# A change to a kernel

A Trainium2 kernel in Tile. Each change is traced through the code before it is run; then its result is given, and at the end why.

## The inputs

From the reference program:

~~~python
D_MODEL = 1024
BATCH = 1
SEQ = 512
DEPTH = 2
GRID_W = 64
CTX_LEN = 256
D_MIX = D_MODEL
ML_HEADS = 4
ML_DH = 64
ML_W = ML_HEADS * ML_DH
ML_CHUNK = 64
ML_CONV = 3
ML_M_INIT = -1e30
ML_COLS = 4 * ML_W + 4 * ML_HEADS
RW_HEADS = 6
RW_DH = 64
RW_W = RW_HEADS * RW_DH
RW_W_LORA = 64
RW_A_LORA = 64
RW_G_LORA = 128
RW_DECAY_SCALE = math.exp(-0.5)
RW_GN_EPS = 64e-5
RW_COLS = 3 * RW_W + 2 * RW_W_LORA + 2 * RW_A_LORA + RW_G_LORA
MLA_HEADS = 6
MLA_NOPE = 64
MLA_ROPE = 32
MLA_V = 64
MLA_Q_RANK = 384
MLA_KV_RANK = 256
MLA_W = MLA_HEADS * MLA_V
MLA_Q_BLOCK = 128
MLA_COLS = MLA_Q_RANK + MLA_KV_RANK + MLA_ROPE
MLA_SCALE = (MLA_NOPE + MLA_ROPE) ** -0.5
ROPE_AXIS_FREQS = MLA_ROPE // 4
ROPE_THETA = 10000.0
N_IN = ML_COLS + RW_COLS + MLA_COLS
PEER_HEADS = 8
PEER_NKEYS = 128
PEER_EXPERTS = PEER_NKEYS * PEER_NKEYS
PEER_DK = 128
PEER_TOPK = 16
PEER_CHUNK = 128
DEEPNORM_ALPHA = (2 * DEPTH) ** 0.25
DEEPNORM_BETA = (8 * DEPTH) ** -0.25
LN_EPS = 1e-6
~~~

The reference program's inputs, by name, type and shape:

~~~text
x: float32 [1, 512, 1024]
c: float32 [1, 1024]
ctx: float32 [1, 256, 1024]
c_ctx: float32 [1024]
w_mod: float32 [2, 1024, 6144]
b_mod: float32 [2, 6144]
w_in: float32 [2, 1024, 3248]
ml_conv_w: float32 [2, 3, 512]
ml_conv_b: float32 [2, 512]
ml_i_bias: float32 [2, 2, 4]
ml_f_bias: float32 [2, 2, 4]
ml_norm_g: float32 [2, 256]
rw_mu: float32 [2, 2, 1536]
rw_w0: float32 [2, 2, 384]
rw_w_up: float32 [2, 2, 64, 384]
rw_a0: float32 [2, 2, 384]
rw_a_up: float32 [2, 2, 64, 384]
rw_g_up: float32 [2, 128, 384]
rw_k_k: float32 [2, 384]
rw_k_a: float32 [2, 384]
rw_r_k: float32 [2, 384]
rw_gn_g: float32 [2, 384]
rw_gn_b: float32 [2, 384]
mla_q_norm_g: float32 [2, 384]
mla_q_up: float32 [2, 384, 576]
mla_kv_norm_g: float32 [2, 256]
mla_kv_up: float32 [2, 256, 768]
w_out: float32 [2, 1024, 1024]
ln_mix_g: float32 [2, 1024]
ln_mix_b: float32 [2, 1024]
peer_w_q: float32 [2, 1024, 2048]
peer_keys: float32 [2, 8, 2, 128, 128]
peer_u: float32 [2, 16384, 1024]
peer_v: float32 [2, 16384, 1024]
ln_ffn_g: float32 [2, 1024]
ln_ffn_b: float32 [2, 1024]
~~~

## The kernel

This version passes the check below. Parts that the changes do not touch are left out, as marked.

~~~python
import math
from contextlib import ExitStack
import numpy as np
# ... lines 4 to 9 stand in the diff
ALU = mybir.AluOpType
AX = mybir.AxisListType
PSUM = bass.MemoryType.PSUM
L = 2
D = 1024
KT = 8
NT = 6
NTOK = 768
CT = 2
ALPHA = (2 * L) ** 0.25
# ... lines 20 to 24 left out
def _consts():
    c = {}
    i128 = np.arange(128)
    c["ident"] = np.eye(128)
    s = (i128 % 64)[:, None]
    t = np.arange(64)[None, :]
    for d, (lt, le) in enumerate(((s < t, s <= t), (s > t, s >= t))):
        c[f"gmask{d}"] = np.concatenate([lt, le], 1)
        g = c[f"gmask{d}"]
        c[f"gpad{d}"] = np.concatenate([g & (i128[:, None] < 64), g & (i128[:, None] >= 64)], 1)
        for b in (1, 2, 4, 8, 16, 32):
            r, q = (i128 % 64)[:, None], np.arange(64)[None, :]
            same = (r // (2 * b)) == (q // (2 * b))
            lo, hi = (r // b) % 2 == 1, (q // b) % 2 == 0
            m = same & ((lo & hi) if d == 0 else (~lo & ~hi))
            c[f"lev{d}_{b}"] = m if b == 1 else np.concatenate([m & (i128[:, None] < 64), m & (i128[:, None] >= 64)], 1)
        r1 = (i128 % 64)[:, None]
        same = (r1 // 2) == (t // 2)
        c[f"levT{d}"] = same & ((s < t) if d == 0 else (s > t))
        q = np.arange(128)[None, :]
# ... lines 45 to 54 stand in the diff
for _k, _v in _C.items():
    _COFF[_k] = (_CW[_group(_k)], _v.shape[1])
    _CW[_group(_k)] += _v.shape[1]
def _rope_tables():
    f = 10000.0 ** (-np.arange(8, dtype=np.float32) / np.float32(8))
    p = np.arange(512)
    ang = np.stack([(p // 64)[:, None] * f, (p % 64)[:, None] * f], 1).astype(np.float32)
    cos = np.ones((32, NTOK), np.float32)
    sin = np.zeros((32, NTOK), np.float32)
    for a in range(2):
        for half in range(2):
            r = slice(a * 16 + half * 8, a * 16 + half * 8 + 8)
            cos[r, 256:] = np.cos(ang[:, a]).T
            sin[r, 256:] = np.sin(ang[:, a]).T * (-1 if half == 0 else 1)
    return cos, sin
def _fm(a, n):
    a = np.asarray(a)
    return np.ascontiguousarray(a.reshape((a.shape[0], n, 128) + a.shape[2:]).swapaxes(1, 2))
def _swap32(a):
    i = np.arange(32)
    return a[..., np.where(i % 16 < 8, i + 8, i - 8)]
def lay(inputs):
# ... lines 77 to 79 left out
    o["c"] = np.ascontiguousarray(np.stack([g["c_ctx"], g["c"][0]], 1).reshape(8, 128, 2).swapaxes(0, 1))
    o["w_mod"] = np.ascontiguousarray(g["w_mod"].reshape(L, 8, 128, 12, 512).transpose(0, 3, 2, 1, 4))
    bm = np.zeros((L, 128, 3, 512), np.float32)
    for q in range(4):
        for st in range(2):
            bm[:, 32 * q + st] = g["b_mod"].reshape(L, 3, 4, 512)[:, :, q]
    o["b_mod"] = bm
    w = g["w_in"]
    gates = w[..., 1024:1040]
    order = [0, 1, 2, 3, 8, 9, 10, 11, 4, 5, 6, 7, 12, 13, 14, 15]
    kr = w[..., 2576 + 640:3248]
    last = np.concatenate([kr, _swap32(kr), gates[..., order], np.zeros((L, D, 48), np.float32)], -1)
    w_fm = np.concatenate([w[..., :512], w[..., 1040:2576], w[..., 2576:2576 + 640], last], -1)
    w_fm = np.concatenate([w_fm, w[..., 512:1024]], -1)
    o["w_in"] = np.ascontiguousarray(w_fm.reshape(L, 8, 128, 26, 128).transpose(0, 3, 2, 1, 4))
    o["cw"] = _fm(g["ml_conv_w"].swapaxes(1, 2), 4)
    o["cb"] = _fm(g["ml_conv_b"], 4)
    gb = np.stack([g["ml_i_bias"].reshape(L, 8), g["ml_f_bias"].reshape(L, 8)], -1)
    o["gb"] = np.zeros((L, 64, 2), np.float32)
# ... lines 99 to 102 left out
    o["w_up"] = np.ascontiguousarray(g["rw_w_up"].reshape(L, 128, 384))
    o["a_up"] = np.ascontiguousarray(g["rw_a_up"].reshape(L, 128, 384))
# ... lines 105 to 109 left out
    o["kvg"] = _fm(g["mla_kv_norm_g"], 2)
    qu = g["mla_q_up"].reshape(L, 384, 6, 96)
    qu = np.concatenate([qu, _swap32(qu[..., 64:])], -1).reshape(L, 384, 768)
    o["q_up"] = _fm(qu, 3)
    ku = g["mla_kv_up"].reshape(L, 256, 6, 128)
    o["k_up"] = _fm(ku[..., :64].reshape(L, 256, 384), 2)
    o["v_up"] = _fm(ku[..., 64:].reshape(L, 256, 384), 2)
    o["w_out"] = _fm(g["w_out"], 8)
    o["lnp"] = np.stack([g["ln_mix_g"], g["ln_mix_b"], g["ln_ffn_g"], g["ln_ffn_b"]], 1)
# ... lines 119 to 124 stand in the diff
    return {k: np.ascontiguousarray(v, dtype=np.float32) for k, v in o.items()}
def _col(j):
    return j * 128 + (2 if j >= CT else 0)
PW = NTOK + 2
TSPANS = ((0, 256), (256, 512))
ORDER = ((0, 1, 2, 3, 4, 5), (1, 0, 5, 4, 3, 2))
class Net:
    def __init__(self, nc, tc, a, out, ctx, probe=None):
        self.nc, self.tc, self.a, self.out, self.ctx = nc, tc, a, out, ctx
# ... lines 134 to 140 stand in the diff
        self.x = [a["x"][t * 128:(t + 1) * 128, :] for t in range(NT)]
    def pool(self, name, bufs, space=None):
        kw = {"space": space} if space is not None else {}
        return self.ctx.enter_context(self.tc.tile_pool(name=name, bufs=bufs, **kw))
    def consts(self, pool, g):
        o = sum(_CW[x] for x in "gmr"[:"gmr".index(g)])
        self.cst[g] = self.t(pool, [128, _CW[g]], "consts_" + g)
        self.nc.sync.dma_start(out=self.cst[g], in_=self.a["consts"][:, o:o + _CW[g]])
# ... lines 149 to 154 stand in the diff
    def t(self, pool, shape, tag, bufs=1, dt=F32):
        self.n += 1
        return pool.tile(shape, dt, name=f"{tag}_{self.n}", tag=tag, bufs=bufs)
    def rsqrt(self, pool, out, v, n, tag):
        nc = self.nc
        i = self.t(pool, [128, n], tag + "i", 2, I32)
        nc.vector.tensor_single_scalar(out=i, in_=v.bitcast(I32), scalar=1, op=ALU.arith_shift_right)
        nc.vector.tensor_scalar(out=out.bitcast(I32), in0=i, scalar1=-1, scalar2=0x5F3759DF, op0=ALU.mult, op1=ALU.add)
        w = self.t(pool, [128, n], tag + "w", 2)
        for _ in range(3):
# ... lines 165 to 167 left out
    def stats(self, pool, x, tag):
        nc = self.nc
        st = self.t(pool, [128, 2, 6], tag + "st", 2)
        for i in range(2):
            nc.vector.bn_stats(out=st[:, i, :], in_=x[:, i * 512:(i + 1) * 512])
        mv = self.t(pool, [128, 2], tag + "mv", 3)
        nc.vector.bn_aggr(out=mv, in_=st)
        v = self.t(pool, [128, 1], tag + "v", 2)
        nc.vector.tensor_scalar_add(out=v, in0=mv[:, 1:2], scalar1=LN_EPS)
        r = self.t(pool, [128, 1], tag + "r", 3)
        self.rsqrt(pool, r, v, 1, tag)
        return mv[:, 0:1], r
    def conditions(self):
        nc, a = self.nc, self.a
        self.mod, self.sc1, self.mrow = {}, {}, {}
        self.silu_c = self.t(self.k, [128, 8, 32], "cvec")
        with self.tc.tile_pool(name="modc", bufs=1) as p:
# ... lines 185 to 189 left out
            nc.scalar.activation(out=th, in_=c2, func=AF.Tanh, scale=0.5)
            nc.vector.tensor_scalar(out=th, in0=th, scalar1=0.5, scalar2=0.5, op0=ALU.mult, op1=ALU.add)
            nc.vector.tensor_mul(out=c[:, :, 0:2], in0=c2, in1=th)
    def modulation(self, p, l, kn, bufs):
        nc, a = self.nc, self.a
        c = self.silu_c
        dr = self.tc.dram_tile([2, 3, 4, 512], F32, name=f"mod_rows{l}")
        m = self.t(self.k, [128, 48, 2], f"mod{l}")
        s1 = self.t(self.k, [128, 48, 2], f"sc1{l}")
        self.mod[l], self.sc1[l], self.mrow[l] = m, s1, dr
        for r in range(3):
            pm = self.bank()
            bm = self.t(p, [128, 512], "bmod", 1)
            nc.sync.dma_start(out=bm, in_=a["b_mod"][l, :, r])
            for k0 in range(0, KT, kn):
                ws = []
                for g in range(4):
                    w = self.t(p, [128, kn, 512], "wmod", bufs)
                    nc.sync.dma_start(out=w, in_=a["w_mod"][l, r * 4 + g, :, k0:k0 + kn])
                    ws.append(w)
                for k in range(kn):
                    for g in range(4):
                        nc.tensor.matmul(pm[32 * g:32 * g + 32, :], lhsT=c[:, k0 + k, :], rhs=ws[g][:, k, :], start=k0 + k == 0, stop=k0 + k == KT - 1)
                    yield
            rows = self.t(p, [128, 512], "mrows", 1)
            nc.vector.tensor_tensor(out=rows, in0=pm, in1=bm, op=ALU.add)
            yield
            pt = self.bank()
            for q in range(4):
                nc.tensor.transpose(pt[:, q * 128:(q + 1) * 128], rows[:, q * 128:(q + 1) * 128], self.ident)
            for g in range(4):
                nc.sync.dma_start(out=dr[:, r, g], in_=rows[32 * g:32 * g + 2, :])
                nc.vector.tensor_copy(out=m[:, r * 16 + g * 4:r * 16 + g * 4 + 4, :],
                                      in_=pt.rearrange("p (q g c) -> p g q c", q=4, g=4)[:, g, :, 0:2])
            yield
        nc.vector.tensor_scalar_add(out=s1, in0=m, scalar1=1.0)
    def gate_rows(self, pool, l, i, s, tag):
        src = self.mrow[l].rearrange("s r g n -> s (r g n)")[s, i * D:(i + 1) * D]
        return self.rows(pool, src, D, tag)
    def rows(self, pool, src, n, tag, bufs=1):
        g = self.t(pool, [128, n], tag, bufs)
        self.nc.sync.dma_start(out=g, in_=src.partition_broadcast(128))
        return g
    def load_x(self, pool, t, tag="xt", bufs=4):
        x = self.t(pool, [128, D], tag, bufs)
        self.nc.sync.dma_start(out=x, in_=self.x[t])
        return x
    def modulate(self, pool, l, i, s, hT, xs=None, c0=None):
        nc = self.nc
        tiles = range(CT) if s == 0 else range(CT, NT)
        w = len(tiles) * 128
        c0 = tiles[0] * 128 if c0 is None else c0
        z = []
        for n, t in enumerate(tiles):
            x = xs[n] if xs else self.load_x(pool, t)
            mean, r = self.stats(pool, x, "md")
            z.append(x)
            nc.vector.tensor_scalar(out=z[n], in0=x, scalar1=mean, scalar2=r, op0=ALU.subtract, op1=ALU.mult)
        for k in range(KT):
            pt = self.bank()
            for n in range(len(tiles)):
                nc.tensor.transpose(pt[:, n * 128:(n + 1) * 128], z[n][:, k * 128:(k + 1) * 128], self.ident)
            sc, sh = self.sc1[l][:, (i + 1) * 8 + k, s:s + 1], self.mod[l][:, i * 8 + k, s:s + 1]
            if k % 2:
                nc.scalar.activation(out=hT[:, k, c0:c0 + w], in_=pt[:, :w], func=AF.Identity, scale=sc, bias=sh)
            else:
                nc.vector.tensor_scalar(out=hT[:, k, c0:c0 + w], in0=pt[:, :w], scalar1=sc, scalar2=sh, op0=ALU.mult, op1=ALU.add)
    def weave(self, *gens):
        live = [[0, n, i, g] for i, (g, n) in enumerate(gens)]
        while live:
            e = min(live, key=lambda z: ((z[0] + 1) / z[1], z[2]))
            e[0] += 1
            if next(e[3], self) is self:
                live.remove(e)
    def flight(self, gens, k, lag):
        gens, live, age = list(gens), [], lag
        while gens or live:
            if gens and len(live) < k and age >= lag:
                live.append(gens.pop(0))
                age = 0
            for g in list(live):
                if next(g, self) is self:
# ... lines 272 to 276 left out
        for name, shape in shapes:
# ... lines 278 to 280 left out
    def sigmoid(self, out, in_, eng=None):
        self.nc.scalar.activation(out=out, in_=in_, func=AF.Tanh, scale=0.5)
        (eng or self.nc.vector).tensor_scalar(out=out, in0=out, scalar1=0.5, scalar2=0.5, op0=ALU.mult, op1=ALU.add)
# ... lines 284 to 287 left out
    def fm(self, ft, ctx=True):
        w = self.win(ft)
        spans = [(c, n, self.bank()) for c, n in TSPANS if c or ctx]
# ... lines 291 to 299 left out
        for c, n, ps in spans:
# ... lines 301 to 303 left out
    def project_mla(self, pw, q, o):
        nc = self.nc
        msc = self.t(pw, [128, NTOK], "csq", 2)
        for c, n, ps in self.fm(21):
# ... lines 308 to 322 left out
        for key, f0, n, g, dim, ctx in (("ckv", 19, 2, "kvg", 256, True), ("cq", 16, 3, "qg", 384, self.need)):
            o[key] = self.t(pw, [128, n, NTOK], key)
            t0 = 0 if ctx else CT
# ... lines 326 to 419 left out
    def mlstm(self, p, o, q):
        nc = self.nc
        S = NTOK
# ... lines 423 to 431 left out
        first = self.t(p, [64, S], "g_first")
# ... lines 433 to 450 left out
        xr = bc
# ... lines 452 to 469 left out
        def unit(t, d):
            need = self.need or t >= CT
# ... lines 472 to 558 left out
        yield from self.flight([unit(t, d) for f, b in zip(ORDER[0], ORDER[1]) for t, d in ((f, 0), (b, 1))], 3, 2)
    def mla(self, p, o):
# ... lines 561 to 581 left out
        sc = self.t(p, [128, NT], "srq")
# ... lines 583 to 585 left out
        def queries(h):
            qT = self.t(p, [96, NTOK], "qT", 2)
            t1 = self.t(p, [128, NTOK], "rt", 2)
            t2 = self.t(p, [128, NTOK], "rt", 2)
            for c, n in TSPANS:
                if c == 0 and not self.need:
                    continue
                cs = slice(c, c + n)
# ... lines 594 to 602 left out
        def unit(h, t):
            spans = TSPANS[:1] if t < CT else TSPANS
# ... lines 605 to 650 left out
    def rwkv(self, p, o, q):
# ... lines 652 to 654 left out
        vt = o["vt"]
# ... lines 656 to 659 left out
        halves = ((0, lo64), (1, hi64))
# ... lines 661 to 667 left out
        first = self.t(p, [128, 384], "p_first")
# ... lines 669 to 687 left out
                nc.tensor.matmul(ps[:, 2 * i:2 * i + 2], lhsT=sq[:, i, :], rhs=self.c("bsel"), start=True, stop=True)
# ... lines 689 to 700 left out
        def unit(j, d):
            need = self.need or j >= CT
# ... lines 703 to 705 left out
            lo, kh = o["lo"], khs[j]
            rows = slice(d * 64, d * 64 + 64)
# ... lines 708 to 728 left out
            A = v4(aq[:, :, 0, :])
# ... lines 730 to 861 left out
            if need:
# ... lines 863 to 871 left out
                last = j in begun
# ... lines 873 to 875 left out
                else:
                    nc.scalar.activation(out=Yv, in_=b6(w[:, :384]), func=AF.Copy)
                yield
            wY, done = self.bank() if need else None, []
            for c in (0, 1) if d == 0 else (1, 0):
# ... lines 881 to 883 left out
                if S0 is not None:
# ... lines 885 to 888 left out
                    if need:
                        done.append(c)
# ... lines 891 to 893 left out
                    for e, r in halves:
                        nc.gpsimd.tensor_tensor(out=tmp[r], in0=S0[r, :, e, :], in1=Hs[r, :, c, :], op=ALU.add)
                    nc.vector.tensor_tensor(out=tmp, in0=tmp, in1=b3(w[:, :192]), op=ALU.add)
                for e, r in halves:
                    nc.vector.tensor_tensor(out=Sn[r, :, e, :], in0=tmp[r], in1=Pe[r, :, c:c + 1].to_broadcast([64, 3, 64]), op=ALU.mult)
                yield
            if not need:
                return
            r = slice(0, 128) if len(done) == 2 else ct_(done[0])
            nc.vector.tensor_tensor(out=Yv[r], in0=Yv[r], in1=b6(wY[r, :384]), op=ALU.add)
            if last:
# ... lines 905 to 911 left out
                for c, r in halves:
                    nc.gpsimd.tensor_tensor(out=bo[r], in0=vt[r, j, :, c, :], in1=bonus[j][r].unsqueeze(2).to_broadcast([64, 6, 64]), op=ALU.mult)
                nc.gpsimd.tensor_tensor(out=z, in0=z, in1=bo, op=ALU.add)
                ps = self.bank()
                nc.tensor.matmul(ps[:, :384], lhsT=o["lo"][:, 2, tk], rhs=q["g_up"], start=True, stop=True)
                nc.vector.tensor_tensor(out=z, in0=z, in1=b6(ps[:, :384]), op=ALU.mult)
                nc.sync.dma_start(out=self.y[j * 128:(j + 1) * 128, 256:640], in_=yR[:, j, :])
        yield from self.flight([unit(t, d) for f, b in zip(ORDER[0], ORDER[1]) for t, d in ((f, 0), (b, 1))], 3, 10)
    def mixer(self, l, need):
        nc, a = self.nc, self.a
        self.l, self.need = l, need
        pool = lambda n, side="left": self.tc.tile_pool(name=f"{n}{l}", bufs=1, side=side)
        o = {}
        self.y = self.tc.dram_tile([NTOK, D], F32, name=f"y{l}")
        with ExitStack() as right:
            with pool("pa") as self.pa:
                self.hT = self.t(self.pa, [128, 8, NTOK], "hT")
                with pool("px") as w:
                    for s in range(2):
                        self.modulate(w, l, 0, s, self.hT)
                with pool("pl") as self.pl:
                    ql = self.param(self.pl, l, ("cw", [128, 4, 3]), ("cb", [128, 4]), ("gb", [64, 2]))
                    ql["mln"] = self.rows(self.pl, a["mln"][l], 256, "p_mln")
                    with pool("at") as w:
# ... lines 936 to 941 left out
                        for _ in self.project_mla(w, q, o):
                            pass
                        self.weave((self.mla(w, o), 84), (self.project_mlstm(self.pl, ql, o), 12))
                    rp = right.enter_context(pool("rp", "right"))
                    qr = self.param(rp, l, ("mu", [128, 12, 2]), ("w0", [128, 3, 2]), ("a0", [128, 3, 2]), ("kv", [128, 3, 3]))
                    with pool("ml") as w:
                        self.consts(w, "m")
                        self.weave((self.mlstm(w, o, ql), 40), (self.project_rwkv(rp, qr, o), 12))
            with pool("rw") as w:
                self.consts(w, "r")
                qr.update(self.param(w, l, ("w_up", [128, 384]), ("a_up", [128, 384]), ("g_up", [128, 384])))
                qr["gng"] = self.rows(w, a["gn"][l, 0], 384, "p_gng")
                qr["gnb"] = self.rows(w, a["gn"][l, 1], 384, "p_gnb")
                for _ in self.rwkv(w, o, qr):
                    pass
    def setup(self):
        nc = self.nc
        self.ones = self.k.tile([128, 1], F32, name="ones")
        nc.vector.memset(self.ones, 1.0)
        self.minit = self.k.tile([64, 1], F32, name="minit")
        nc.vector.memset(self.minit, NEG)
        self.conditions()
        with self.tc.tile_pool(name="mod0", bufs=1) as p:
            for _ in self.modulation(p, 0, 8, 8):
                pass
    def residual(self, p, l, which, s, t, x, z, rows):
        nc = self.nc
        nc.vector.scalar_tensor_tensor(out=x, in0=x, scalar=ALPHA, in1=z, op0=ALU.mult, op1=ALU.add)
        mean, r = self.stats(p, x, "rs")
        nc.vector.tensor_scalar(out=x, in0=x, scalar1=mean, scalar2=r, op0=ALU.subtract, op1=ALU.mult)
        nc.gpsimd.tensor_tensor(out=x, in0=x, in1=rows["g"], op=ALU.mult)
        nc.gpsimd.tensor_tensor(out=x, in0=x, in1=rows["b"], op=ALU.add)
        d = self.tc.dram_tile([128, D], F32, name=f"x_{l}_{which}_{t}")
        nc.sync.dma_start(out=d, in_=x)
        self.x[t] = d
    def project_out(self, p, l, s, w):
        nc, a = self.nc, self.a
        t0 = 0 if s == 0 else CT
        rows = {"g": self.rows(p, a["lnp"][l, 0], D, "lng"), "b": self.rows(p, a["lnp"][l, 1], D, "lnb")}
        gate = self.gate_rows(p, l, 2, s, "gate")
        for t in range(t0, t0 + (2 if s == 0 else 4)):
            x = self.load_x(p, t, bufs=2)
            y = self.t(p, [128, D], "ycat", 2)
            nc.sync.dma_start(out=y, in_=self.y[t * 128:(t + 1) * 128, :])
            yT = self.t(p, [128, 8, 128], "yT", 2)
            for g in range(2):
                ps = self.bank()
                for k in range(4):
                    nc.tensor.transpose(ps[:, k * 128:(k + 1) * 128], y[:, (g * 4 + k) * 128:(g * 4 + k + 1) * 128], self.ident)
                nc.scalar.activation(out=yT[:, g * 4:g * 4 + 4, :], in_=ps.rearrange("p (k n) -> p k n", k=4), func=AF.Copy)
            z = self.t(p, [128, D], "z", 2)
            for g in range(2):
                ps = self.bank()
                cs = slice(g * 512, (g + 1) * 512)
                for k in range(KT):
                    nc.tensor.matmul(ps, lhsT=yT[:, k, :], rhs=w[:, k, cs], start=k == 0, stop=k == KT - 1)
                nc.vector.tensor_tensor(out=z[:, cs], in0=ps, in1=gate[:, cs], op=ALU.mult)
# ... lines 999 to 1071 stand in the diff
        sm = self.t(p, [128, 8], "gsm", 2)
# ... lines 1073 to 1103 stand in the diff
            gs = slice(g * 16, (g + 1) * 16)
# ... lines 1105 to 1110 stand in the diff
                r = rows("v", i)
                if i == 0:
# ... lines 1113 to 1136 stand in the diff
    import concourse.bacc as bacc
    import concourse.tile as tile
    from concourse.bass_utils import run_bass_kernel_spmd
    nc = bacc.Bacc("TRN2", target_bir_lowering=False, num_devices=1)
    arrays = lay(inputs)
    aps = {k: nc.dram_tensor(f"in_{k}", v.shape, F32, kind="ExternalInput").ap() for k, v in arrays.items()}
    out = nc.dram_tensor("out_0", (512, D), F32, kind="ExternalOutput").ap()
    with tile.TileContext(nc) as tc, ExitStack() as ctx:
        Net(nc, tc, aps, out, ctx).run()
    r = run_bass_kernel_spmd(nc, [{f"in_{k}": v for k, v in arrays.items()}], core_ids=[0])
    return r.results[0]["out_0"].reshape(1, 512, D)
~~~

## The check

Each version is built for the chip and then run in the instruction-level simulator with its race detector on. The run must end, and the outputs must be finite and agree with the reference within bounds. A version can fail by a data race, a semaphore race, a deadlock, NaN or inf, wrong values, a read of memory that it has not written, or a refusal by the build. The simulator fills memory that was never written with NaN and refuses most reads of bytes that still belong to an earlier tile. Tile gives a tile its slot at its first write; tiles of one tag take their slots in the order in which the code first writes them, while other ready work may be reordered; a deadlock over slots is found when the kernel is built.

## Change 1, to the kernel above

~~~diff
--- before.py
+++ after.py
@@ -4,6 +4,7 @@
 import concourse.bass as bass
 from concourse import mybir
 F32 = mybir.dt.float32
+F32R = mybir.dt.float32r
 I32 = mybir.dt.int32
 U32 = mybir.dt.uint32
 AF = mybir.ActivationFunctionType
@@ -45,10 +46,10 @@
         c[f"cmask{d}"] = np.where((i128[:, None] <= q) if d == 0 else (i128[:, None] >= q), 0.0, NEG)
     c["id64"] = np.concatenate([np.eye(64), np.eye(64)], 0)
     c["bsel"] = np.stack([i128 < 64, i128 >= 64], 1)
-    c["iota16"] = np.tile(np.arange(16)[None], (128, 1))
+    c["iota"] = np.tile(i128[None], (128, 1))
     return {k: np.asarray(v, np.float32) for k, v in c.items()}
 def _group(name):
-    return "g" if name in ("ident", "bsel", "iota16") else "m" if name[:3] == "cma" else "r"
+    return "g" if name in ("ident", "bsel", "iota") else "m" if name[:3] == "cma" else "r"
 _C = _consts()
 _C = {k: _C[k] for g in "gmr" for k in _C if _group(k) == g}
 _COFF, _CW = {}, {g: 0 for g in "gmr"}
@@ -119,6 +120,7 @@
     o["w_q"] = np.ascontiguousarray(g["peer_w_q"].reshape(L, 8, 128, 16, 128).transpose(0, 3, 2, 1, 4))
     o["keys"] = np.ascontiguousarray(g["peer_keys"].reshape(L, 16, 128, 128).transpose(0, 3, 1, 2))
     o["u"] = g["peer_u"].reshape(L * 16384, D)
+    o["u_t"] = g["peer_u"].reshape(L, 128, 128, 8, 128).transpose(0, 1, 4, 3, 2)
     o["v"] = g["peer_v"].reshape(L * 16384, D)
     o["consts"] = np.concatenate(list(_C.values()), 1)
     o["cos"], o["sin"] = _rope_tables()
@@ -134,7 +136,6 @@
         self.probe = probe or (lambda *z: None)
         self.n = 0
         self.k = self.pool("const", 1)
-        self.ps = self.pool("ps", 1, PSUM)
         self.cst = {}
         self.consts(self.k, "g")
         self.ident = self.c("ident")
@@ -149,6 +150,11 @@
     def c(self, name):
         o, w = _COFF[name]
         return self.cst[_group(name)][:, o:o + w]
+    def psum(self, name):
+        return self.tc.tile_pool(name=name, bufs=1, space=PSUM)
+    def pt(self, ps, tag):
+        self.n += 1
+        return ps.tile([128, 512], F32, name=f"{tag}_{self.n}", tag=tag, bufs=1)
     def bank(self, tag="b", bufs=8):
         self.n += 1
         return self.ps.tile([128, 512], F32, name=f"{tag}_{self.n}", tag=tag, bufs=bufs)
@@ -999,73 +1005,93 @@
                 yield
             self.residual(p, l, "m", s, t, x, z, rows)
             yield
-    def peer(self, l, s):
-        nc, a = self.nc, self.a
-        S = 256 if s == 0 else 512
-        T = S // 128
-        t0 = 0 if s == 0 else CT
-        with self.tc.tile_pool(name=f"pe{l}{s}", bufs=1) as p:
-            hs, sc = [], []
-            for t in range(T):
-                hs.append(self.load_x(p, t0 + t))
-                sc.append(self.t(p, [128, 16, 128], "score", 4))
-            with self.tc.tile_pool(name=f"pq{l}{s}", bufs=1) as w_:
-                sh = self.gate_rows(w_, l, 3, s, "shr")
-                sr = self.gate_rows(w_, l, 4, s, "scr")
-                nc.vector.tensor_scalar_add(out=sr, in0=sr, scalar1=1.0)
-                hT = self.t(w_, [128, 8, S], "hT")
-                self.modulate(w_, l, 3, s, hT, hs, 0)
-                for h in hs:
-                    nc.gpsimd.tensor_tensor(out=h, in0=h, in1=sr, op=ALU.mult)
-                    nc.gpsimd.tensor_tensor(out=h, in0=h, in1=sh, op=ALU.add)
-                keys = self.t(w_, [128, 16, 128], "keys")
-                nc.sync.dma_start(out=keys, in_=a["keys"][l])
-                for c in range(16):
-                    w = self.t(w_, [128, 8, 128], "wq", 4)
-                    nc.sync.dma_start(out=w, in_=a["w_q"][l, c])
-                    ps = self.bank()
-                    for k in range(KT):
-                        nc.tensor.matmul(ps[:, :S], lhsT=w[:, k, :], rhs=hT[:, k, :], start=k == 0, stop=k == KT - 1)
-                    qT = self.t(w_, [128, S], "pqT", 2)
-                    nc.scalar.activation(out=qT, in_=ps[:, :S], func=AF.Copy)
-                    ps = self.bank()
-                    for t in range(T):
-                        nc.tensor.matmul(ps[:, t * 128:(t + 1) * 128], lhsT=qT[:, t * 128:(t + 1) * 128], rhs=keys[:, c, :], start=True, stop=True)
-                    for t in range(T):
-                        nc.scalar.activation(out=sc[t][:, c, :], in_=ps[:, t * 128:(t + 1) * 128], func=AF.Copy)
-            with self.tc.tile_pool(name=f"pg{l}{s}", bufs=1) as g:
-                rows = {"g": self.rows(g, a["lnp"][l, 2], D, "lng"), "b": self.rows(g, a["lnp"][l, 3], D, "lnb")}
-                gate = self.gate_rows(g, l, 5, s, "gate")
-                for t in range(T):
-                    eid, w = self.route(g, l, sc[t])
-                    y = self.experts(g, hs[t], eid, w)
-                    nc.gpsimd.tensor_tensor(out=y, in0=y, in1=gate, op=ALU.mult)
-                    x = self.load_x(g, t0 + t, "xr", 2)
-                    self.residual(g, l, "f", s, t0 + t, x, y, rows)
+    def split(self, pool, x, shape, tag, bufs, lo_eng):
+        nc = self.nc
+        hi = self.t(pool, shape, tag + "hi", bufs, F32R)
+        lo = self.t(pool, shape, tag + "lo", bufs, F32R)
+        nc.scalar.activation(out=hi, in_=x, func=AF.Copy)
+        lo_eng.tensor_tensor(out=lo, in0=x, in1=hi.bitcast(F32), op=ALU.subtract)
+        return hi, lo
+    def hidden(self, p, w, l, s, tiles, keep):
+        nc = self.nc
+        n = len(tiles) * 128
+        hi = self.t(p, [128, 8, n], f"hh{tiles[0]}", 1, F32R)
+        lo = self.t(p, [128, 8, n], f"hl{tiles[0]}", 1, F32R)
+        z = []
+        for t in tiles:
+            x = self.t(self.pe if t in keep else w, [128, D], "hrow" if t in keep else "xt", 2 if t in keep else 4)
+            nc.sync.dma_start(out=x, in_=self.x[t])
+            mean, r = self.stats(w, x, "md")
+            nc.vector.tensor_scalar(out=x, in0=x, scalar1=mean, scalar2=r, op0=ALU.subtract, op1=ALU.mult)
+            z.append(x)
+        for k in range(KT):
+            pt = self.bank()
+            for i in range(len(tiles)):
+                nc.tensor.transpose(pt[:, i * 128:(i + 1) * 128], z[i][:, k * 128:(k + 1) * 128], self.ident)
+            h = self.t(w, [128, 512], "hm", 2)
+            nc.scalar.activation(out=h[:, :n], in_=pt[:, :n], func=AF.Identity, scale=self.sc1[l][:, 32 + k, s:s + 1], bias=self.mod[l][:, 24 + k, s:s + 1])
+            nc.vector.tensor_copy(out=hi[:, k, :], in_=h[:, :n])
+            nc.gpsimd.tensor_tensor(out=lo[:, k, :], in0=h[:, :n], in1=hi[:, k, :].bitcast(F32), op=ALU.subtract)
+        rows = [z[i] for i, t in enumerate(tiles) if t in keep]
+        if rows:
+            sh = self.gate_rows(w, l, 3, s, "shr")
+            sr = self.gate_rows(w, l, 4, s, "scr")
+            for h in rows:
+                nc.vector.scalar_tensor_tensor(out=h, in0=sr, scalar=1.0, in1=h, op0=ALU.add, op1=ALU.mult)
+                nc.gpsimd.tensor_tensor(out=h, in0=h, in1=sh, op=ALU.add)
+                self.hrow.append(h)
+        return hi, lo
     def top16(self, p, val, idx, s, n):
         nc = self.nc
-        rest = self.t(p, [128, 256], "rest", 2)
+        rest = self.t(p, [128, 128], "rest", 2)
         nc.vector.max(out=val[:, 0:8], in_=s)
         nc.vector.max_index(out=idx[:, 0:8], in_max=val[:, 0:8], in_values=s)
         nc.vector.match_replace(out=rest[:, :n], in_to_replace=val[:, 0:8], in_values=s, imm_value=NEG)
         nc.vector.max(out=val[:, 8:16], in_=rest[:, :n])
         nc.vector.max_index(out=idx[:, 8:16], in_max=val[:, 8:16], in_values=rest[:, :n])
-    def route(self, p, l, sc):
-        nc = self.nc
-        val = self.t(p, [128, 16, 16], "tkv", 2)
-        idx = self.t(p, [128, 16, 16], "tki", 2, U32)
+    def scores(self, p, w_, l, spans):
+        nc, a = self.nc, self.a
+        keys = self.t(w_, [128, 16, 128], "keys")
+        nc.sync.dma_start(out=keys, in_=a["keys"][l])
+        best = {}
+        for _, _, tiles in spans:
+            for t in tiles:
+                best[t] = (self.t(p, [128, 16, 16], f"tkv{t}"), self.t(p, [128, 16, 16], f"tki{t}", 1, U32))
         for c in range(16):
-            self.top16(p, val[:, c, :], idx[:, c, :], sc[:, c, :], 128)
-        idf = self.t(p, [128, 8, 2, 16], "tkf", 2)
-        nc.vector.tensor_copy(out=idf.rearrange("p h a j -> p (h a) j"), in_=idx)
-        cand = self.t(p, [128, 8, 16, 16], "cand", 1)
+            w = self.t(w_, [128, 8, 128], "wq", 3)
+            nc.sync.dma_start(out=w, in_=a["w_q"][l, c])
+            wh, wl = self.split(w_, w, [128, 8, 128], "wq", 2, nc.gpsimd)
+            for hi, lo, tiles in spans:
+                n = len(tiles) * 128
+                ps = self.bank()
+                for k in range(KT):
+                    for u, v, (x, y) in ((0, 0, (wh, hi)), (0, 1, (wh, lo)), (1, 0, (wl, hi))):
+                        nc.tensor.matmul(ps[:, :n], lhsT=x[:, k, :], rhs=y[:, k, :], start=k + u + v == 0, stop=k == KT - 1 and u == 1)
+                qT = self.t(w_, [128, n], "pqT", 2)
+                nc.scalar.activation(out=qT, in_=ps[:, :n], func=AF.Copy)
+                ps = self.bank()
+                for i in range(len(tiles)):
+                    nc.tensor.matmul(ps[:, i * 128:(i + 1) * 128], lhsT=qT[:, i * 128:(i + 1) * 128], rhs=keys[:, c, :], start=True, stop=True)
+                sc = self.t(w_, [128, n], "score", 3)
+                nc.scalar.activation(out=sc, in_=ps[:, :n], func=AF.Copy)
+                for i, t in enumerate(tiles):
+                    self.top16(w_, best[t][0][:, c, :], best[t][1][:, c, :], sc[:, i * 128:(i + 1) * 128], 128)
+        return best
+    def route(self, p, val, idx):
+        nc = self.nc
+        idf = self.t(p, [128, 8, 2, 16], "tkf", 1)
+        nc.gpsimd.tensor_copy(out=idf.rearrange("p h a j -> p (h a) j"), in_=idx)
         v = val.rearrange("p (h a) j -> p h a j", a=2)
-        nc.vector.tensor_tensor(out=cand, in0=v[:, :, 0, :].unsqueeze(3).to_broadcast([128, 8, 16, 16]),
-                                in1=v[:, :, 1, :].unsqueeze(2).to_broadcast([128, 8, 16, 16]), op=ALU.add)
+        s1, s2 = v[:, :, 0, :], v[:, :, 1, :]
+        cand = self.t(p, [128, 8, 80], "cand", 1)
+        nc.vector.tensor_tensor(out=cand[:, :, 0:16], in0=s1[:, :, 0:1].to_broadcast([128, 8, 16]), in1=s2, op=ALU.add)
+        nc.vector.tensor_tensor(out=cand[:, :, 16:72].rearrange("p h (a b) -> p h a b", b=8), in0=s1[:, :, 1:8].unsqueeze(3).to_broadcast([128, 8, 7, 8]),
+                                in1=s2[:, :, 0:8].unsqueeze(2).to_broadcast([128, 8, 7, 8]), op=ALU.add)
+        nc.vector.tensor_tensor(out=cand[:, :, 72:80], in0=s1[:, :, 8:16], in1=s2[:, :, 0:1].to_broadcast([128, 8, 8]), op=ALU.add)
         best = self.t(p, [128, 8, 16], "best", 2)
         pos = self.t(p, [128, 8, 16], "pos", 2, U32)
         for h in range(8):
-            self.top16(p, best[:, h, :], pos[:, h, :], cand[:, h].rearrange("p a b -> p (a b)"), 256)
+            self.top16(p, best[:, h, :], pos[:, h, :], cand[:, h, :], 80)
         w = self.t(p, [128, 8, 16], "gw", 2)
         nc.vector.tensor_tensor(out=w, in0=best, in1=best[:, :, 0:1].to_broadcast([128, 8, 16]), op=ALU.subtract)
         nc.scalar.activation(out=w, in_=w, func=AF.Exp)
@@ -1073,31 +1099,108 @@
         nc.vector.tensor_reduce(out=sm, in_=w, axis=AX.X, op=ALU.add)
         nc.vector.reciprocal(out=sm, in_=sm)
         nc.vector.tensor_tensor(out=w, in0=w, in1=sm.unsqueeze(2).to_broadcast([128, 8, 16]), op=ALU.mult)
+        f = []
+        for i, (op, c) in enumerate(((ALU.logical_shift_right, 3), (ALU.bitwise_and, 7), (None, 0))):
+            q = pos
+            if op is not None:
+                q = self.t(p, [128, 8, 16], f"ppu{i}", 1, U32)
+                nc.vector.tensor_single_scalar(out=q, in_=pos, scalar=c, op=op)
+            f.append(self.t(p, [128, 8, 16], f"ppf{i}", 1))
+            nc.gpsimd.tensor_copy(out=f[i], in_=q)
+        o8, lo, pf = f
+        b8 = self.t(p, [128, 8, 16], "ppb", 1)
+        nc.gpsimd.tensor_scalar(out=pf, in0=pf, scalar1=-72.0, scalar2=0.0, op0=ALU.add, op1=ALU.max)
+        nc.gpsimd.tensor_scalar(out=b8, in0=o8, scalar1=1.0, scalar2=8.0, op0=ALU.is_equal, op1=ALU.mult)
+        nc.gpsimd.tensor_tensor(out=lo, in0=lo, in1=pf, op=ALU.subtract)
+        nc.gpsimd.tensor_tensor(out=lo, in0=lo, in1=b8, op=ALU.add)
+        nc.gpsimd.tensor_scalar(out=o8, in0=o8, scalar1=-1.0, scalar2=0.0, op0=ALU.add, op1=ALU.max)
+        nc.gpsimd.tensor_tensor(out=o8, in0=o8, in1=pf, op=ALU.add)
         parts = []
-        for i, (op, c) in enumerate(((ALU.logical_shift_right, 4), (ALU.bitwise_and, 15))):
-            q = self.t(p, [128, 8, 16], f"ppu{i}", 1, U32)
-            nc.vector.tensor_single_scalar(out=q, in_=pos, scalar=c, op=op)
-            f = self.t(p, [128, 8, 16], f"ppf{i}", 1)
-            nc.vector.tensor_copy(out=f, in_=q)
+        for i, q in enumerate((o8, lo)):
+            e = self.t(p, [128, 8, 16], f"ppe{i}", 2)
             eq = self.t(p, [128, 8, 16, 16], "eq", 2)
-            nc.vector.tensor_tensor(out=eq, in0=f.unsqueeze(3).to_broadcast([128, 8, 16, 16]),
-                                    in1=self.c("iota16")[:, None, None, :].to_broadcast([128, 8, 16, 16]), op=ALU.is_equal)
-            nc.vector.tensor_tensor(out=eq, in0=eq, in1=idf[:, :, i, :].unsqueeze(2).to_broadcast([128, 8, 16, 16]), op=ALU.mult)
-            e = self.t(p, [128, 8, 16], f"ppe{i}", 1)
+            nc.vector.tensor_tensor(out=eq, in0=q.unsqueeze(3).to_broadcast([128, 8, 16, 16]),
+                                    in1=self.c("iota")[:, None, None, 0:16].to_broadcast([128, 8, 16, 16]), op=ALU.is_equal)
+            nc.gpsimd.tensor_tensor(out=eq, in0=eq, in1=idf[:, :, i, :].unsqueeze(2).to_broadcast([128, 8, 16, 16]), op=ALU.mult)
             nc.vector.tensor_reduce(out=e, in_=eq, axis=AX.X, op=ALU.add)
-            parts.append(e)
-        ef = parts[0]
-        nc.vector.tensor_scalar(out=ef, in0=ef, scalar1=128.0, scalar2=float(l * 16384), op0=ALU.mult, op1=ALU.add)
-        nc.vector.tensor_tensor(out=ef, in0=ef, in1=parts[1], op=ALU.add)
-        eid = self.t(p, [128, 128], "eid", 2, U32)
-        nc.vector.tensor_copy(out=eid, in_=ef.rearrange("p h k -> p (h k)"))
-        return eid, w.rearrange("p h k -> p (h k)")
-    def experts(self, p, h, eid, w):
+            parts.append(e.rearrange("p h k -> p (h k)"))
+        return parts[0], parts[1], w.rearrange("p h k -> p (h k)")
+    def gates(self, p, i1, i2, w, G):
+        nc = self.nc
+        ps = self.bank()
+        for i, z in enumerate((i1, i2, w)):
+            nc.tensor.transpose(ps[:, i * 128:(i + 1) * 128], z, self.ident)
+        sl = self.t(p, [128, 3, 128], "slots", 2)
+        nc.scalar.activation(out=sl, in_=ps[:, :384].rearrange("p (i n) -> p i n", i=3), func=AF.Copy)
+        io = self.c("iota")
+        for h in range(2):
+            st = self.t(p, [128, 128, 64], "stage", 2)
+            for t0 in range(0, 64, 4):
+                o1 = self.t(p, [128, 4, 128], "oh1", 3)
+                o2 = self.t(p, [128, 4, 128], "oh2", 3)
+                ps = self.bank()
+                for i in range(4):
+                    t = h * 64 + t0 + i
+                    nc.vector.tensor_scalar(out=o1[:, i, :], in0=io, scalar1=sl[:, 0, t:t + 1], scalar2=sl[:, 2, t:t + 1], op0=ALU.is_equal, op1=ALU.mult)
+                    nc.gpsimd.tensor_scalar(out=o2[:, i, :], in0=io, scalar1=sl[:, 1, t:t + 1], scalar2=None, op0=ALU.is_equal)
+                    nc.tensor.matmul(ps[:, i * 128:(i + 1) * 128], lhsT=o2[:, i, :], rhs=o1[:, i, :], start=True, stop=True)
+                nc.scalar.activation(out=st[:, :, t0:t0 + 4].rearrange("p i t -> p t i"), in_=ps.rearrange("p (t i) -> p t i", t=4), func=AF.Copy)
+                yield
+            nc.sync.dma_start(out=G[:, :, h * 64:(h + 1) * 64], in_=st)
+    def dense(self, p, ps, l, hi, lo, G, T, ys):
         nc, a = self.nc, self.a
-        y = self.t(p, [128, D], "py", 2)
-        act = self.t(p, [128, 128], "act", 2)
+        n = T * 128
+        last = T == 4
+        acc = [[self.pt(ps, f"acc{t}{h}") for h in range(2)] for t in range(3 if last else T)]
+        ysb = self.t(self.pe, [128, D], "ysb") if last else None
+        for t in range(T):
+            ys.append(acc[t] if t < 3 else [ysb[:, 0:512], ysb[:, 512:1024]])
+        PASSES = ((0, 0), (0, 1), (1, 0))
+        def first(i):
+            u = self.t(p, [128, 8, 128], "ut", 2)
+            nc.sync.dma_start(out=u, in_=a["u_t"][l, i])
+            v = self.t(p, [128, D], "vt", 2)
+            nc.sync.dma_start(out=v, in_=a["v"][l * 16384 + i * 128:l * 16384 + (i + 1) * 128, :])
+            g = self.t(p, [128, T, 128], "gt", 2)
+            nc.sync.dma_start(out=g, in_=G[:, :, i, :].rearrange("t p n -> p t n"))
+            us = self.split(p, u, [128, 8, 128], "u", 2, nc.vector)
+            vs = self.split(p, v, [128, D], "v", 3, nc.gpsimd)
+            A = self.pt(ps, "A")
+            for k in range(KT):
+                for x, y in PASSES:
+                    nc.tensor.matmul(A[:, :n], lhsT=us[x][:, k, :], rhs=(hi, lo)[y][:, k, :], start=k + x + y == 0, stop=k == KT - 1 and x == 1)
+            c = self.t(p, [128, n], "c", 2)
+            nc.scalar.activation(out=c, in_=A[:, :n], func=AF.Gelu_apprx_tanh)
+            nc.gpsimd.tensor_tensor(out=c, in0=c, in1=g.rearrange("p t n -> p (t n)"), op=ALU.mult)
+            return self.split(p, c, [128, n], "c", 3, nc.vector), vs
+        def second(i, cs, vs):
+            order = [(t, h) for t in range(min(T, 3)) for h in range(2)]
+            if last:
+                order.insert(0, (3, 0))
+                order.insert(5, (3, 1))
+            for t, h in order:
+                b = acc[t][h] if t < 3 else self.pt(ps, "spill")
+                s0, s1 = (i == 0, i == 127) if t < 3 else (True, True)
+                for x, y in PASSES:
+                    nc.tensor.matmul(b, lhsT=cs[x][:, t * 128:(t + 1) * 128], rhs=vs[y][:, h * 512:(h + 1) * 512], start=s0 and x + y == 0, stop=s1 and x == 1)
+                if t == 3:
+                    y = ysb[:, h * 512:(h + 1) * 512]
+                    if i == 0:
+                        nc.vector.tensor_copy(out=y, in_=b)
+                    else:
+                        nc.vector.tensor_tensor(out=y, in0=y, in1=b, op=ALU.add)
+        nxt = first(0)
+        for i in range(128):
+            cur = nxt
+            if i + 1 < 128:
+                nxt = first(i + 1)
+            yield
+            second(i, *cur)
+            yield
+    def gathered(self, p, h, eid, w, y, act):
+        nc, a = self.nc, self.a
         def rows(tab, i):
-            r = self.t(p, [128, D], "rows", 8)
+            r = self.t(p, [128, D], "rows", 6)
             nc.gpsimd.indirect_dma_start(out=r, out_offset=None, in_=a[tab], in_offset=bass.IndirectOffsetOnAxis(ap=eid[:, i:i + 1], axis=0))
             return r
         for g in range(8):
@@ -1105,6 +1208,7 @@
             for i in range(g * 16, (g + 1) * 16):
                 r = rows("u", i)
                 nc.vector.tensor_tensor_reduce(out=r, in0=r, in1=h, scale=1.0, scalar=0.0, op0=ALU.mult, op1=ALU.add, accum_out=act[:, i:i + 1])
+                yield
             nc.scalar.activation(out=act[:, gs], in_=act[:, gs], func=AF.Gelu_apprx_tanh)
             nc.vector.tensor_tensor(out=act[:, gs], in0=act[:, gs], in1=w[:, gs], op=ALU.mult)
             for i in range(g * 16, (g + 1) * 16):
@@ -1113,24 +1217,75 @@
                     nc.vector.tensor_scalar_mul(out=y, in0=r, scalar1=act[:, 0:1])
                 else:
                     nc.vector.scalar_tensor_tensor(out=y, in0=r, scalar=act[:, i:i + 1], in1=y, op0=ALU.mult, op1=ALU.add)
-        return y
+                yield
+    def peer(self, l, need):
+        nc, a = self.nc, self.a
+        dn, ga = ([2, 3, 4, 5], [0, 1]) if need else ([2, 3, 4], [5])
+        T = len(dn)
+        G = self.tc.dram_tile([T, 128, 128, 128], F32, name=f"gates{l}")
+        pool = lambda n, side="left": self.tc.tile_pool(name=f"{n}{l}", bufs=1, side=side)
+        eids, self.hrow = [], []
+        with pool("pe") as self.pe:
+            pe = self.pe
+            with ExitStack() as sp, pool("rt", "right") as rt:
+                self.ps = sp.enter_context(self.psum(f"ps_p{l}"))
+                with pool("pq", "right") as w:
+                    hi, lo = self.hidden(pe, w, l, 1, dn, [])
+                    ghi, glo = self.hidden(w, w, l, 0 if need else 1, ga, ga)
+                    best = self.scores(rt, w, l, [(hi, lo, dn), (ghi, glo, ga)])
+                with pool("pg", "right") as w:
+                    for j, t in enumerate(dn):
+                        i1, i2, wt = self.route(w, *best[t])
+                        for _ in self.gates(w, i1, i2, wt, G[j]):
+                            pass
+                    for t in ga:
+                        i1, i2, wt = self.route(w, *best[t])
+                        nc.vector.tensor_scalar(out=i1, in0=i1, scalar1=128.0, scalar2=float(l * 16384), op0=ALU.mult, op1=ALU.add)
+                        nc.vector.tensor_tensor(out=i1, in0=i1, in1=i2, op=ALU.add)
+                        eid = self.t(pe, [128, 128], "eid", 2, U32)
+                        nc.vector.tensor_copy(out=eid, in_=i1)
+                        wk = self.t(pe, [128, 128], "wk", 2)
+                        nc.vector.tensor_copy(out=wk, in_=wt)
+                        eids.append((eid, wk))
+            with ExitStack() as sp, pool("de") as p, pool("gg", "right") as q:
+                ps = sp.enter_context(self.psum(f"ps_d{l}"))
+                rows = {"g": self.rows(q, a["lnp"][l, 2], D, "lng"), "b": self.rows(q, a["lnp"][l, 3], D, "lnb")}
+                ys = []
+                def fetch():
+                    gate = self.gate_rows(q, l, 5, 0 if need else 1, "gate")
+                    for t, h, (eid, wk) in zip(ga, self.hrow, eids):
+                        y = self.t(q, [128, D], "py", 2)
+                        yield from self.gathered(q, h, eid, wk, y, self.t(q, [128, 128], "act", 2))
+                        nc.gpsimd.tensor_tensor(out=y, in0=y, in1=gate, op=ALU.mult)
+                        x = self.load_x(q, t, "xr", 1)
+                        self.residual(q, l, "f", 0, t, x, y, rows)
+                        yield
+                self.weave((self.dense(p, ps, l, hi, lo, G, T, ys), 257), (fetch(), 258 * len(ga)))
+                gate = self.gate_rows(q, l, 5, 1, "gate")
+                for t, halves in zip(dn, ys):
+                    y = self.t(q, [128, D], "py", 2)
+                    for h, z in enumerate(halves):
+                        cs = slice(h * 512, (h + 1) * 512)
+                        nc.vector.tensor_tensor(out=y[:, cs], in0=z, in1=gate[:, cs], op=ALU.mult)
+                    x = self.load_x(q, t, "xr", 1)
+                    self.residual(q, l, "f", 1, t, x, y, rows)
     def run(self):
         nc = self.nc
-        self.setup()
         for l in range(L):
             need = l < L - 1
-            self.mixer(l, need)
-            with self.tc.tile_pool(name=f"wo{l}", bufs=1) as p:
-                w = self.t(p, [128, 8, D], "wout")
-                nc.sync.dma_start(out=w, in_=self.a["w_out"][l])
-                out = lambda: (yield from (z for s in range(0 if need else 1, 2) for z in self.project_out(p, l, s, w)))
-                gens = [(out(), 18)]
-                if l + 1 < L:
-                    gens.append((self.modulation(p, l + 1, 1, 16), 31))
-                self.weave(*gens)
-            for s in range(2):
-                if need or s == 1:
-                    self.peer(l, s)
+            with self.psum(f"ps_m{l}") as self.ps:
+                if l == 0:
+                    self.setup()
+                self.mixer(l, need)
+                with self.tc.tile_pool(name=f"wo{l}", bufs=1) as p:
+                    w = self.t(p, [128, 8, D], "wout")
+                    nc.sync.dma_start(out=w, in_=self.a["w_out"][l])
+                    out = lambda: (yield from (z for s in range(0 if need else 1, 2) for z in self.project_out(p, l, s, w)))
+                    gens = [(out(), 18)]
+                    if l + 1 < L:
+                        gens.append((self.modulation(p, l + 1, 1, 16), 31))
+                    self.weave(*gens)
+            self.peer(l, need)
         for t in range(CT, NT):
             nc.sync.dma_start(out=self.out[(t - CT) * 128:(t - CT + 1) * 128, :], in_=self.x[t])
 def kernel(**inputs):
~~~

### Trace

1. The diff in order.
   - An `F32R` alias is added. `iota16` (16 columns) becomes `iota` (128 columns) in group "g".
   - Input `u_t` is a transposed copy of `peer_u`.
   - The lifelong PSUM pool goes; `psum` makes pools per phase and `pt` takes tiles in them.
   - `split`, `hidden` and `scores` replace the old scoring, with the query projection in three float32r passes.
   - `route` takes 80 candidates instead of 256.
   - `gates` writes a dense gate table `G` in DRAM. `dense` runs all 128 blocks of experts for the tiles `dn`. `gathered` keeps the indirect path for the tiles `ga`.
   - `peer` and `run` are rewritten around these.

2. Do the PSUM pools fit? `ps_m` and `ps_p` each use tag "b" with 8 bufs of [128, 512] fp32, which is 8 banks. `run` leaves the `with self.psum(f"ps_m{l}")` block before `self.peer`, and `sp` closes `ps_p` before `ps_d` opens. In `dense` with T=4 the tags are acc00 to acc21 (6), `A` and `spill`: 8 banks. With T=3 there is no spill: 7. `setup`, which needs `bank()` in `modulation`, now sits inside `ps_m0`, so `self.ps` exists at its first use.

3. Do 80 candidates still hold the true top 16? A pair (a, b), zero-based in sorted order, can be in the top 16 only if (a+1)(b+1) is at most 16. Row 0 keeps b=0..15; rows 1..7 keep b=0..7, and (1,8) would give 18; rows 8..15 keep b=0, and (8,1) gives 18. That is 16+56+8 = 80, matching slices 0:16, 16:72, 72:80.

4. Decode by hand.
   - pos=13: o8=1, lo=5, pf=max(-59,0)=0, b8=8, so lo=13 and o8=0. Right.
   - pos=16: o8=2, lo=0, giving a=1, b=0.
   - pos=71: o8=8, lo=7, giving a=7, b=7.
   - pos=79: o8=9, lo=7, pf=7, so lo=0 and o8=8+7=15. Right.
   - pos=3: o8=max(-1,0)=0, lo=3.

   `b8` is read from `o8` before the line that lowers it, and `pf` is formed before either use. All three float copies are written by the loop over `f`.

5. Orientation of the gate table. `sl[:, 0, t]` holds i1 per slot, `sl[:, 1, t]` i2, `sl[:, 2, t]` the weight. The matmul with `lhsT=o2`, `rhs=o1` gives [i2, i1], so `st` is [i2, i1, token] and `G[j]` the same. Per half, t0 = 0, 4, ..., 60 fills all 64 columns before the DMA; h=1 uses t = 64..127. `dense` reads `G[:, :, i, :]` as [i2, T, token] for i1=i. `u_t` is transposed to [l, i1, d within k, k, i2], so `u[:, k, :]` is [d, i2] and `A` is [i2, token]. The `v` rows `l*16384 + i*128 + p` have p=i2. All agree with expert = 128*i1 + i2, which is also the `eid` formula.

6. Accumulation groups. In `scores`, `start` is true only at k=u=v=0 and `stop` at k=7, u=1. In `second` for t<3, start comes at i=0 first pass and stop at i=127 last pass, each group alone in its bank. The PSUM page of the Trainium skill says a `first_mm` clears bits over the whole bank and quadrants; here no second group shares an open bank. The spill groups open and close within three matmuls; i=0 copies into `ysb`, later trips add. In `gates` four starts share one bank at disjoint columns, but each is a single matmul, so nothing later accumulates.

7. Can the slots lock? `first(i+1)` is written before `second(i)`. At i=0, `vhi` and `chi` have blocks 0 and 1 live with 3 slots; `uhi` has 2 and dies at `A`. `A` has one slot: block 2's matmul needs only block 1's Gelu, already written. `spill` is taken twice per trip: the second take needs the vector op on the first, and that op is written straight after the first's matmuls. The vector's lo split of `c(i+1)` depends on PE work written earlier. Trip 126 is alike; trip 127 makes no `first`. No cycle.

8. Tags in the woven `fetch`: `rows` 6, each consumed by the next vector op; `act` 2 and `py` 2 for at most two `ga` tiles; later `dn` tiles take `py` after the earlier `residual` has read it. `gate` has one slot and its second take follows the last use of the first. `ys` is filled on the generator's first step and read after `weave` ends, with `ps_d` still open.

9. Space, roughly, in KiB per partition. `pe`: 32 for hi and lo, 8 hrow, 4 ysb, 2 ids. `de`: 8+8+4+16+24+4+12 = 76. `gg`: about 50. `pg`: 64 stage, 16 eq, 12 one-hots and some more, beside `rt` at 12. Every phase of `peer` stays well below the roughly 208 usable.

10. Operand legality. Every gpsimd operand in the new code (`h`, `u`, `v`, `c`, `o2`, `idf`, `pos`) is SBUF; PSUM reads are on scalar or vector. `y[:, cs]` takes one PSUM input. Every float32r matmul operand comes from `split` or from `hidden`, whose outputs are declared F32R, so no plain fp32 tile enters such a matmul, and both sides share the dtype. Whether the build takes an F32R output from gpsimd, the Trainium skill does not say. As to accuracy, hi·hi, hi·lo and lo·hi leave only the lo·lo term.

11. Who writes what is read? `hrow` is filled in place after its transposes, which the tile dependency orders. `eid` and `wk` live in `pe` past the close of `pg`. `G` and the `x_` rows are DRAM tiles, so the read in `dense` waits on the `gates` stores. When `need` is false, tile 5 goes through `ga` with s=1 in `hidden` and in the gate row, and 2, 3, 4 through `dn`; the final loop reads tiles 2 to 5, all renewed.

12. Weighing. No place followed to a fault. The riskiest access is `G`, written by [i2, i1, half of the tokens] and read by i1 slice; the DRAM tile dependency and the matching axis order of step 5 close it. What remains is builder acceptance of float32r outputs. The forecast is a pass.

Verdict before the run: it passes the check (chance of passing: 77 in 100).

### Result

The version passed the check.

## Why change 1 passed

A near version was refused by the build:

~~~text
AssertionError: tensor_tensor on nc.gpsimd: is_equal with in0 dt.float32, in1 dt.float32 and out dt.float32 has no Pool-engine datapath: with a floating-point out the Pool engine runs only pow, or add, subtract and mult on floating-point inputs (neuron-cc: NCC_IBIR766 "the Pool engine only supports pow/add/subtract/mult for float TensorTensor", or NCC_IXCG966 / NCC_IXCG083 when in0 is a 32- or 64-bit integer); use nc.vector.tensor_tensor
  line 1301, in kernel: Net(nc, tc, aps, out, ctx).run()
  line 1289, in run: self.peer(l, need)
  line 1239, in peer: i1, i2, wt = self.route(w, *best[t])
  line 1123, in route: eng.tensor_tensor(out=eq, in0=q.unsqueeze(3).to_broadcast([128, 8, 16, 16]),
~~~

From that version to this one:

~~~diff
--- before.py
+++ after.py
@@ -1119,9 +1119,8 @@
         for i, q in enumerate((o8, lo)):
             e = self.t(p, [128, 8, 16], f"ppe{i}", 2)
-            eq = self.t(p, [128, 8, 16, 16], "eq", 1)
-            eng = nc.vector if i else nc.gpsimd
-            eng.tensor_tensor(out=eq, in0=q.unsqueeze(3).to_broadcast([128, 8, 16, 16]),
-                              in1=self.c("iota")[:, None, None, 0:16].to_broadcast([128, 8, 16, 16]), op=ALU.is_equal)
-            eng.tensor_tensor(out=eq, in0=eq, in1=idf[:, :, i, :].unsqueeze(2).to_broadcast([128, 8, 16, 16]), op=ALU.mult)
+            eq = self.t(p, [128, 8, 16, 16], "eq", 2)
+            nc.vector.tensor_tensor(out=eq, in0=q.unsqueeze(3).to_broadcast([128, 8, 16, 16]),
+                                    in1=self.c("iota")[:, None, None, 0:16].to_broadcast([128, 8, 16, 16]), op=ALU.is_equal)
+            nc.gpsimd.tensor_tensor(out=eq, in0=eq, in1=idf[:, :, i, :].unsqueeze(2).to_broadcast([128, 8, 16, 16]), op=ALU.mult)
             nc.vector.tensor_reduce(out=e, in_=eq, axis=AX.X, op=ALU.add)
             parts.append(e.rearrange("p h k -> p (h k)"))
~~~

The easiest place to break was the one-hot selection in `route`. The near version chose `eng = nc.vector if i else nc.gpsimd`, so its first trip (i=0, `q` being `o8`) put `ALU.is_equal` in a `tensor_tensor` on `nc.gpsimd`, with float32 inputs and output. The build stopped at exactly that line: with a floating-point output the Pool engine runs only pow, or add, subtract and mult on floating-point inputs. That rule comes from the message.

The passing version writes `nc.vector.tensor_tensor(out=eq, ..., op=ALU.is_equal)` on both trips and leaves only `op=ALU.mult` on `nc.gpsimd`, which the message allows. Its other printed Pool `tensor_tensor` calls use add, subtract or mult. The Pool `is_equal` calls that remain, for `b8` and `o2`, are `tensor_scalar`, a form the message does not name and the build accepted. `eq` also goes from one buffer to two; no run shows that one buffer would fail.

The rest holds by the printed lines: 16+56+8 = 80 candidates with a matching decode, and at most 8 PSUM banks per phase. The simulator pass settles nothing about the chip.

The trace in hindsight. The forecast was right. Steps 2 to 8 rest on recounted numbers that hold: 8 and 7 banks, 80 candidates, the decoded positions, the axes of `G`. Step 10 met the deciding place but tested only memory and dtype; it never tested which operation each Pool `tensor_tensor` runs, though `is_equal` and `mult` on `eq` are split between engines for that reason.

Step 10 is false in "Every gpsimd operand in the new code (`h`, `u`, `v`, `c`, `o2`, `idf`, `pos`)": `u` is no Pool operand, since its split is called with `nc.vector`.

Its open doubt is settled for the build: float32r outputs written by `nc.gpsimd` in `split` and `hidden` were accepted.

To carry over. When elementwise work is moved to or shared with `nc.gpsimd`, check the operation as well as the operand memory: a floating-point `tensor_tensor` there may be pow, add, subtract or mult, and one with `is_equal` must stay on `nc.vector`.
